# A change to a kernel

A Trainium2 kernel in raw Bass for eight cores. Each change is traced through the code before it is run; then its result is given, and at the end why.

## The inputs

From the reference program:

~~~python
D_MODEL = 1024
BATCH = 4
SEQ = 4096
DEPTH = 2
DEC_BATCH = 128
DEC_SEQ = 4
PAST_LEN = 16384
ATT_HEADS = 8
ATT_KV_HEADS = 2
HEAD_DIM = 64
GROUP = ATT_HEADS // ATT_KV_HEADS
ATT_WIDTH = ATT_HEADS * HEAD_DIM
KV_WIDTH = ATT_KV_HEADS * HEAD_DIM
WINDOW = 128
Q_BLOCK = 128
ROT_DIM = HEAD_DIM // 4
ROPE_THETA = 500000.0
HG_HEADS = 4
HG_DK = 128
HG_DV = 128
HG_KEY_WIDTH = HG_HEADS * HG_DK
HG_VAL_WIDTH = HG_HEADS * HG_DV
HG_CHUNK = 32
MIX_WIDTH = ATT_WIDTH + HG_VAL_WIDTH
IN_WIDTH = ATT_WIDTH + 2 * KV_WIDTH + 2 * HG_KEY_WIDTH + 2 * HG_VAL_WIDTH
D_FF = 4 * D_MODEL
EPS = 1e-6
def setup_inputs(seed: int = 0) -> dict:
    key = jax.random.key(seed)
    ks = jax.random.split(key, 16)
    f32 = jnp.float32
    nrm = lambda k, shape: jax.random.normal(k, shape, dtype=f32)
    return {
        'x_prompt': nrm(ks[0], (BATCH, SEQ, D_MODEL)),
        'x_sample': nrm(ks[1], (DEC_BATCH, DEC_SEQ, D_MODEL)),
        'cache_k': nrm(ks[2], (DEPTH, DEC_BATCH, WINDOW, ATT_KV_HEADS, HEAD_DIM)),
        'cache_v': nrm(ks[3], (DEPTH, DEC_BATCH, WINDOW, ATT_KV_HEADS, HEAD_DIM)),
        'state_hgrn': 0.3 * nrm(ks[4], (DEPTH, DEC_BATCH, HG_HEADS, HG_DK, HG_DV)),
        'attn_norm': 1.0 + 0.02 * nrm(ks[5], (DEPTH, D_MODEL)),
        'w_in': nrm(ks[6], (DEPTH, D_MODEL, IN_WIDTH)) * D_MODEL ** -0.5,
        'att_sinks': 0.5 * nrm(ks[7], (DEPTH, ATT_HEADS)),
        'hgrn_lower_bounds': 0.1 * nrm(ks[8], (DEPTH, HG_KEY_WIDTH)),
        'hgrn_out_norm': 1.0 + 0.02 * nrm(ks[9], (DEPTH, HG_DV)),
        'w_o': nrm(ks[10], (DEPTH, MIX_WIDTH, D_MODEL)) * MIX_WIDTH ** -0.5,
        'mlp_norm': 1.0 + 0.02 * nrm(ks[11], (DEPTH, D_MODEL)),
        'w_up': nrm(ks[12], (DEPTH, D_MODEL, D_FF)) * D_MODEL ** -0.5,
        'w_down': nrm(ks[13], (DEPTH, D_FF, D_MODEL)) * D_FF ** -0.5,
        'final_norm': 1.0 + 0.02 * nrm(ks[14], (D_MODEL,)),
    }
~~~

## The kernel

This version passes the check below. Parts that the changes do not touch are left out, as marked.

~~~python
import numpy as np
from contextlib import ExitStack
import concourse.bass as bass
import concourse.mybir as mybir
from concourse.bass_utils import run_bass_kernel_spmd
F32 = mybir.dt.float32
BF16 = mybir.dt.bfloat16
AF = mybir.ActivationFunctionType
ALU = mybir.AluOpType
AX = mybir.AxisListType
D = 1024
SEQ = 4096
NA = 21
NM = 11
GS = 6
NSMP = 16
PAST = 16384
EPS = 1e-6
# ... lines 19 to 25 stand in the diff
        self.nc = nc
        self.es = es
        self.eng = {'pe': nc.tensor, 'act': nc.scalar, 'dve': nc.vector, 'pool': nc.gpsimd, 'sp': nc.sync}
# ... lines 29 to 31 left out
        self.last_write = {}
# ... lines 33 to 35 left out
    def _wait(self, e, tok):
        key, val = tok
        if self.seen[e].get(key, 0) >= val:
            return
        self.seen[e][key] = val
        self.eng[e].wait_ge(self.semh[key], val)
    def op(self, e, fn, reads=(), writes=(), dma=None):
        deps = []
        for r in reads:
            if r in self.last_write:
                deps.append(self.last_write[r])
        for w in writes:
            rs = self.reads_since.get(w, ())
            if rs:
                deps.extend(rs)
            elif w in self.last_write:
                deps.append(self.last_write[w])
        mx = {}
        for key, val in deps:
            if key == 'pe' and e == 'pe' and dma is None:
                continue
            if val > mx.get(key, 0):
                mx[key] = val
        for key, val in mx.items():
            self._wait(e, (key, val))
        self.nins += 1
        if dma is None:
            self.cnt[e] += 1
            tok = (e, self.cnt[e])
            fn(self.eng[e]).then_inc(self.semh[e], 1)
        else:
            k = 'dma:' + dma
            if k not in self.semh:
                self.semh[k] = self.es.enter_context(self.nc.semaphore('d%d' % len(self.semh)))
            self.dma_cnt[k] = self.dma_cnt.get(k, 0) + 16
            tok = (k, self.dma_cnt[k])
            fn(self.eng[e]).then_inc(self.semh[k], 16)
        for r in reads:
            self.reads_since.setdefault(r, []).append(tok)
        for w in writes:
# ... lines 76 to 81 stand in the diff
        for e in self.ENGS:
            for t in toks:
                self._wait(e, t)
    def emit(self):
        self.barrier()
def bc(ap, axis, shape):
    return ap.unsqueeze(axis).broadcast_to(shape)
def build_program():
    nc = bass.Bass("TRN2", target_bir_lowering=False)
    def din(name, shape, dt=F32):
        return nc.dram_tensor(name, list(shape), dt, kind="ExternalInput").ap()
    def dout(name, shape):
        return nc.dram_tensor(name, list(shape), F32, kind="ExternalOutput").ap()
    def dscr(name, shape):
        return nc.dram_tensor(name, list(shape), F32, kind="Internal").ap()
# ... lines 97 to 99 left out
    ck = din("ck", [2, NSMP, 128, 128])
    cv = din("cv", [2, NSMP, 128, 128])
    st_in = din("st_in", [2, NSMP, 4, 128, 128])
    gains = din("gains", [48, 128])
# ... lines 104 to 113 left out
    c_identb = din("c_identb", [128, 128])
# ... lines 115 to 118 left out
    c_negm = din("c_negm", [128, 3, 128])
    c_mrel = din("c_mrel", [2, 128, 128])
    c_mkd = din("c_mkd", [2, 128, 128])
    c_ma = din("c_ma", [2, 128, 128])
    c_indp = din("c_indp", [128, 16])
    c_inds = din("c_inds", [128, 16])
    c_mc0 = din("c_mc0", [128, 128])
    c_mns = din("c_mns", [128, 128])
# ... lines 127 to 138 left out
    with ExitStack() as es:
# ... lines 140 to 148 left out
        X = [sb("X%d" % i, [128, D]) for i in range(4)]
# ... lines 150 to 156 left out
        negm = sb("negm", [128, 3, 128], BF16)
        mrel = sb("mrel", [128, 2, 128]); mkd = sb("mkd", [128, 2, 128]); ma = sb("ma", [128, 2, 128], BF16)
        indp = sb("indp", [128, 16]); inds = sb("inds", [128, 16])
        mc0 = sb("mc0", [128, 128], BF16); mns = sb("mns", [128, 128], BF16)
# ... lines 161 to 164 left out
        EPS_AP = sb("eps_ap", [128, 1])
        sst_ = sb("sstat", [128, 16])
        ss, rstd, nrstd, dmy = [sst_[:, i:i + 1] for i in range(4)]
# ... lines 168 to 172 left out
        ft = sb("ft", [128, 6 * 512])
        FT = [ft[:, i * 512:(i + 1) * 512] for i in range(6)]
        FK = ['ft%d' % i for i in range(6)]
        qa, e1, qh, fg, kk, cl = FT
        QA, E1, QH, FG, KK, CL = FK
# ... lines 178 to 181 left out
        vaug = [sb("vaug%d" % i, [128, 2, 65], BF16) for i in range(3)]
        pT = [sb("pT%d" % i, [128, 4, 128], BF16) for i in range(2)]
        den = sb("den", [128, 4]); rden = sb("rden", [128, 4])
        mix = sb("mix", [128, D], BF16)
# ... lines 186 to 192 left out
        qeT = tq[:, 0:4, :]; qeTs = tq[:, 4:8, :]; mixT = tq[:]
# ... lines 194 to 197 left out
        S = [sb("S%d" % l, [128, 4, 128]) for l in range(2)]
# ... lines 199 to 202 left out
        FB = [ps("FB0", [128, 512]), ps("FB1", [128, 512])]
        BB = [ps("BB0", [128, 512]), ps("BB1", [128, 512]), ps("BB2", [128, 512])]
        UB = ps("UB", [128, 512])
        DB = [ps("DB0", [128, 512]), ps("DB1", [128, 512])]
        BK = ['BB0', 'BB1', 'BB2']
        P = Prog(nc, es)
# ... lines 209 to 213 left out
        def bfv(bank):
            return bank[:].bitcast(BF16)
        def fb():
            i = nxt('fb')
# ... lines 218 to 225 stand in the diff
                P.op('pool', lambda e: e.dma_start(out=w_o_sb[:, hf * 4:hf * 4 + 4, :], in_=w_o[l][hf * 512:(hf + 1) * 512, :].rearrange("(k p) n -> p k n", p=128)), writes=['w_o%d' % hf], dma='lw_o%d' % hf)
# ... lines 227 to 231 left out
        def load_wd(l, p_, slot):
            wd = ring[slot][1]
            for hf in range(2):
# ... lines 235 to 241 stand in the diff
            P.op('sp', lambda e: e.dma_start(out=t[:], in_=d), writes=[t.name], dma='c%d' % i)
        def load_cs(c0, n):
            P.op('sp', lambda e: e.dma_start(out=cosp[:, 0:n, :], in_=c_cosp[:, c0:c0 + n, :]), writes=['cosp'], dma='l_cos')
            P.op('sp', lambda e: e.dma_start(out=sinp[:, 0:n, :], in_=c_sinp[:, c0:c0 + n, :]), writes=['sinp'], dma='l_sin')
        def load_onb(l):
            P.op('sp', lambda e: e.dma_start(out=onb[:], in_=onorm[l:l + 1, :].partition_broadcast(128)), writes=['onb'], dma='l_onb')
        load_cs(0, NA)
# ... lines 249 to 263 stand in the diff
        P.op('act', lambda e: e.activation(out=lb1[:], in_=lb1[:], func=AF.Exp), reads=['lb1'], writes=['lb1'])
        P.op('dve', lambda e: e.tensor_scalar_add(out=lb1[:], in0=lb1[:], scalar1=1.0), reads=['lb1'], writes=['lb1'])
# ... lines 266 to 284 stand in the diff
            if slot is None:
# ... lines 286 to 288 left out
            def f(e):
                e.activation(out=jk[0:np_], in_=xt.rearrange("p (k t) -> p k t", k=8), func=AF.Square, accum_out=s_[0:np_])
                return e.activation(out=dmy, in_=dmy, func=AF.Copy)
            P.op('act', f, reads=[xkey], writes=jkeys + [sskey, 'dmy'])
            P.op('act', lambda e: e.activation(out=s_[0:np_], in_=s_[0:np_], func=AF.Ln, scale=1.0 / D, bias=EPS_AP[0:np_]), reads=[sskey, 'eps_ap'], writes=[sskey])
# ... lines 294 to 331 left out
        def rotary(src, nh, cos_ap, sin_ap, skey, dst, dkey, perm):
            x1_ = src[:, :, 0:8]; x2_ = src[:, :, 8:16]
            cb = bc(cos_ap, 1, [128, nh, 8]); sn = bc(sin_ap, 1, [128, nh, 8])
# ... lines 335 to 344 left out
        def tr_bf(bank, bkey, srcs, skeys, col0=0):
            def f(e):
                ins = None
                for i, s_ in enumerate(srcs):
                    ins = e.transpose(bfv(bank)[:, col0 + i * 128:col0 + i * 128 + 128], s_, identb[:])
                return ins
            P.op('pe', f, reads=list(skeys) + ['identb'], writes=[bkey])
# ... lines 352 to 361 left out
        def F_tile(t):
            l, sl, par, is_smp, last = t['l'], t['sl'], t['par'], t['smp'], t['last']
# ... lines 364 to 444 left out
        def hg_norm(par):
            po, pk = BB[2], BK[2]
            def fsq(e):
                for h in range(4):
                    e.activation(out=atm[:, h, :], in_=po[:, h * 128:(h + 1) * 128], func=AF.Square, accum_out=sso[:, h:h + 1])
                return e.activation(out=dmy, in_=dmy, func=AF.Copy)
            P.op('act', fsq, reads=[pk], writes=['atm', 'sso', 'dmy'])
            P.op('act', lambda e: e.activation(out=sso[:], in_=sso[:], func=AF.Ln, scale=1.0 / 128.0, bias=EPS_AP[:]), reads=['sso', 'eps_ap'], writes=['sso'])
            P.op('act', lambda e: e.activation(out=rso[:], in_=sso[:], func=AF.Exp, scale=-0.5), reads=['sso'], writes=['rso'])
            def fmx(e):
                ins = None
                for h in range(4):
                    ins = e.scalar_tensor_tensor(out=mix[:, 512 + h * 128:512 + (h + 1) * 128], in0=po[:, h * 128:(h + 1) * 128], scalar=rso[:, h:h + 1],
                                                 in1=gate[par][:, h * 128:(h + 1) * 128], op0=ALU.mult, op1=ALU.mult)
                return ins
# ... lines 460 to 470 stand in the diff
                for hf in range(2):
                    def fw(e):
                        ins = None
                        for kc in range(hf * 4, hf * 4 + 4):
                            ins = e.matmul(bank[:], lhsT=mixT[:, kc, :], rhs=w_o_sb[:, kc, half * 512:(half + 1) * 512], start=(kc == 0), stop=(kc == 7))
# ... lines 476 to 480 left out
            P.op('sp', lambda e: e.dma_start(out=xp[t['g'] * 128:(t['g'] + 1) * 128, :], in_=xt[:]), reads=[xkey], writes=['xp%d' % t['g']], dma='oX%d' % t['xs'])
            ready.add(t['g'])
        def B_tile(t):
# ... lines 484 to 486 left out
            bgc, bgk = bg[par], 'bg%d' % par
            if t['scale_S']:
                P.op('pool', lambda e: e.tensor_scalar(out=S[0][:], in0=S[0][:], scalar1=mB, scalar2=None, op0=ALU.mult), reads=['S0', 'role'], writes=['S0'])
            P.op('pool', lambda e: e.tensor_copy(out=Sp[:], in_=S[0][:]), reads=['S0'], writes=['Sp'])
            tr_bf(BB[0], BK[0], [qe[:, h, :] for h in range(4)], ['qe'])
            P.op('act', lambda e: e.activation(out=qeT.rearrange("p h t -> p (h t)"), in_=bfv(BB[0])[:, 0:512], func=AF.Copy), reads=[BK[0]], writes=['tq0'])
            yield 1
            tr_bf(BB[1], BK[1], [ke[:, h, :] for h in range(4)], ['ke'])
            kev = bfv(BB[1])[:, 0:512].rearrange("p (h c t) -> p h c t", h=4, c=4)
            P.op('dve', lambda e: e.tensor_copy(out=Kc[0], in_=kev[:, :, 0, :]), reads=[BK[1]], writes=['Kc0'])
            for i in range(1, 4):
                c0 = (0, 0, 2, 5)[i]
# ... lines 499 to 506 stand in the diff
                    for i in range(4):
                        ins = e.matmul(BB[0][0:32 * (i + 1), h * 128 + 32 * i:h * 128 + 32 * i + 32], lhsT=Kc[i][:, h, :], rhs=qeT[:, h, 32 * i:32 * i + 32], start=True, stop=True)
                return ins
# ... lines 510 to 515 stand in the diff
                ins = None
                for h in range(4):
                    ins = e.matmul(BB[1][:, h * 128:(h + 1) * 128], lhsT=kd[par][:, h * 128:(h + 1) * 128], rhs=vhc[:, h * 128:(h + 1) * 128], start=True, stop=True)
                return ins
            P.op('pe', fu, reads=['kd%d' % par, vhk], writes=[BK[1]])
            def fupd(e):
                ins = None
                for h in range(4):
                    ins = e.scalar_tensor_tensor(out=S[0][:, h, :], in0=S[0][:, h, :], scalar=bgc[:, h, 13:14], in1=BB[1][:, h * 128:(h + 1) * 128], op0=ALU.mult, op1=ALU.add)
                return ins
            P.op('dve', fupd, reads=['S0', bgk, BK[1]], writes=['S0'])
# ... lines 527 to 542 left out
            for g in range(2):
                for bi, (kp, mk) in enumerate(blocks):
# ... lines 545 to 553 left out
                    def fpv_emit(psi=psi, kp=kp, bi=bi, g=g):
# ... lines 555 to 560 left out
                        P.op('pe', fpv, reads=['pT%d' % psi, 'vaug%d' % kp], writes=[BK[2]])
                        if bi == nb - 1:
                            finish_g(l, g, BB[2], BK[2])
# ... lines 564 to 568 left out
        def fence(a, b):
            P.op('pool', lambda e: e.memset(sst_[:, 10:11], 0.0), reads=[], writes=list(a) + list(b) + ['dmy2'])
        def B_sample(t):
# ... lines 572 to 583 stand in the diff
            P.op('dve', lambda e: e.tensor_copy(out=Kc[3], in_=bfv(BB[1])[:, 0:512].rearrange("p (h t) -> p h t", h=4)), reads=[BK[1]], writes=['Kc3'])
            yield 1
            def fa(e):
                ins = None
                for h in range(4):
                    ins = e.matmul(BB[0][:, h * 128:(h + 1) * 128], lhsT=Kc[3][:, h, :], rhs=qeT[:, h, :], start=True, stop=True)
                return ins
            P.op('pe', fa, reads=['Kc3', 'tq0'], writes=[BK[0]])
            P.op('dve', lambda e: e.tensor_tensor(out=atm[:], in0=BB[0][:].rearrange("p (h t) -> p h t", h=4), in1=bc(ma[:, 1, :], 1, [128, 4, 128]), op=ALU.mult),
                 reads=[BK[0], 'ma'], writes=['atm'])
            def fo(e):
                ins = None
                for h in range(4):
                    ins = e.matmul(BB[2][:, h * 128:(h + 1) * 128], lhsT=atm[:, h, :], rhs=vhc[:, h * 128:(h + 1) * 128], start=(h == 0), stop=False, skip_group_check=True)
                return ins
            P.op('pe', fo, reads=['atm', vhk], writes=[BK[2]])
# ... lines 600 to 606 stand in the diff
                P.op('dve', lambda e: e.memset(pT[i_][:], 0.0), writes=['pT%d' % i_])
            def ld_v(c):
                for g in range(2):
                    P.op('pool', lambda e: e.dma_start(out=vcs[c % 2][:, :, g, 0:64], in_=cv[sl, c * 4:(c + 1) * 4, :, g * 64:(g + 1) * 64].rearrange("j k d -> k j d")),
                         reads=['vcs%d' % (c % 2)] if g else [], writes=['vcs%d' % (c % 2)], dma='l_vc%d_%d' % (c % 2, g))
            def ld_st(j):
                s_ = j % 3
                P.op('sp', lambda e: e.dma_start(out=sst[s_], in_=st_in[sl, j].rearrange("h k v -> k h v")), writes=['sst%d' % s_], dma='l_st%d' % s_)
# ... lines 615 to 617 left out
            ld_st(1)
            yield 1
# ... lines 620 to 626 stand in the diff
                P.op('act', lambda e: e.activation(out=atm[:].rearrange("p h d -> p (h d)"), in_=kd[par][:], func=AF.Copy, scale=inds[:, j:j + 1]), reads=['kd%d' % par, 'inds'], writes=['atm'])
                yield 1
                for g in range(2):
# ... lines 630 to 634 left out
                    P.op('dve', lambda e: e.tensor_tensor(out=psl, in0=psl, in1=bc(mc0[:, j:64:16], 1, [128, 4, 4]), op=ALU.mult), reads=['pT%d' % g, 'mc0'], writes=['pT%d' % g])
# ... lines 636 to 650 left out
                for g in range(2):
                    psl = pT[g][:, :, j:64:16]
                    def fpv(e):
                        ins = None
                        for hh in range(4):
                            ins = e.matmul(BB[g][:, hh * 128:hh * 128 + 65], lhsT=pT[g][:, hh, :], rhs=vcs[c % 2][:, j % 4, g, :], start=(j == 0 and hh == 0), stop=False, skip_group_check=True)
                        return ins
                    P.op('pe', fpv, reads=['pT%d' % g, 'vcs%d' % (c % 2)], writes=[BK[g]])
                    P.op('dve', lambda e: e.memset(psl, 0.0), writes=['pT%d' % g])
                P.op('dve', lambda e: e.tensor_tensor(out=sst[s_], in0=sst[s_], in1=bc(bgc[:, :, j], 2, [128, 4, 128]), op=ALU.mult), reads=['sst%d' % s_, bgk], writes=['sst%d' % s_])
                P.op('dve', lambda e: e.tensor_tensor(out=sst[s_].rearrange("p h d -> p (h d)"), in0=sst[s_].rearrange("p h d -> p (h d)"), in1=bank[:], op=ALU.add), reads=['sst%d' % s_, bkey], writes=['sst%d' % s_])
                P.op('sp', lambda e: e.dma_start(out=ns_s[sl, j].rearrange("h k v -> k h v"), in_=sst[s_]), reads=['sst%d' % s_], dma='o_st%d' % s_)
                if j + 2 < NSMP:
                    ld_st(j + 2)
# ... lines 665 to 670 stand in the diff
                P.op('pe', lambda e: e.matmul(bank[:], lhsT=kT[t['kv']][64 * g:64 * g + 64, :], rhs=qTc[64 * g:64 * g + 64, :, :], start=True, stop=True), reads=['kT%d' % t['kv'], qTk], writes=[bkey])
                P.op('act', lambda e: e.activation(out=pT[g][:].rearrange("p h t -> p (h t)"), in_=bank[:], func=AF.Exp, scale=0.125), reads=[bkey], writes=['pT%d' % g])
                P.op('pool', lambda e: e.tensor_tensor(out=pT[g][:], in0=pT[g][:], in1=bc(mns[:], 1, [128, 4, 128]), op=ALU.mult), reads=['pT%d' % g, 'mns'], writes=['pT%d' % g])
            yield 1
            for g in range(2):
                def fpv(e):
                    ins = None
                    for hh in range(4):
                        ins = e.matmul(BB[g][:, hh * 128:hh * 128 + 65], lhsT=pT[g][:, hh, :], rhs=vaug[t['kv']][:, g, :], start=False, stop=True, skip_group_check=True)
# ... lines 680 to 685 left out
        def K_tile(t):
# ... lines 687 to 695 left out
            if i == NA - 1:
# ... lines 697 to 704 left out
                tr_bf(bank, bkey, [kab[:]], ['kab'])
                P.op('act', lambda e: e.activation(out=kT[t['kv']][:], in_=bfv(bank)[:, 0:128], func=AF.Copy), reads=[bkey], writes=['kT%d' % t['kv']])
# ... lines 707 to 713 left out
            P.op('act', lambda e: e.activation(out=vh[par][:], in_=bank[:], func=AF.Copy, scale=rs), reads=[bkey, rk], writes=['vh%d' % par])
# ... lines 715 to 720 stand in the diff
                ins = None
                for h in range(4):
                    ins = e.matmul(BB[2][:, h * 16:h * 16 + 16], lhsT=fgp[:, h * 128:(h + 1) * 128], rhs=indp[:], start=True, stop=True)
                return ins
            P.op('pe', fbg, reads=[FGp, 'indp'], writes=[BK[2]])
            P.op('act', lambda e: e.activation(out=e1p, in_=BB[par][:], func=AF.Exp), reads=[BK[par]], writes=[E1p])
            P.op('act', lambda e: e.activation(out=bg[par][:], in_=BB[2][:, 0:64].rearrange("p (h c) -> p h c", h=4), func=AF.Exp), reads=[BK[2]], writes=['bg%d' % par])
            P.op('pool', lambda e: e.tensor_tensor(out=kd[par][:], in0=kkp, in1=e1p, op=ALU.mult), reads=[KKp, E1p], writes=['kd%d' % par])
# ... lines 729 to 744 left out
        tiles = []
# ... lines 746 to 764 left out
        for i in range(NA):
            add('T', kv=kvn(), l=0, part=0, i=i, ci=i, par=flip(), pmask=None if i == 0 else 1)
        add('S', kv=kv_[0], l=0, part=0, smp=True, sl=0, par=par_[0], i=NA)
        for i in range(NM):
            add('T', kv=kvn(), l=1, part=1, i=i, ci=i, par=flip(), pmask=2 if i == 0 else 1, scale_S=(i == 0), last=(i == NM - 1))
        for i in range(NA):
            add('K', kv=(kv_[0] + 1) % 3, l=2, part=2, i=i, par=i % 2)
        for i in range(NM):
            add('T', kv=kvn(), l=2, part=3, i=i, ci=i, par=flip(), last=(i == NM - 1))
        add('S', kv=kv_[0], l=2, part=3, smp=True, sl=1, par=par_[0], i=NM)
# ... lines 775 to 781 stand in the diff
        def can_load(t):
            if t['part'] in (0,):
                return True
            if t['part'] == 1:
                return ('x1', t['i']) in stored
            if t['part'] == 2:
                return ('x1', t['i']) in stored
            if t['smp']:
                return ('x1', NA) in stored
            return ('x2', t['i']) in stored
        def load_x(t):
            xs, i = t['xs'], t['i']
            xt, xkey = X[xs], 'X%d' % xs
            dm = 'lX%d' % xs
# ... lines 796 to 801 stand in the diff
                if t['k'] > 0:
                    ld(xt[:], xkey, x_a[i * 128:(i + 1) * 128, :], dm)
            elif t['part'] == 1:
                ld(xt[:], xkey, x_m[i * 128:(i + 1) * 128, :], dm)
                ld(X[3][:], 'X3', x1[i * 128:(i + 1) * 128, :], 'lX3', ['x1_%d' % i])
                P.op('dve', lambda e: e.scalar_tensor_tensor(out=xt[:], in0=X[3][:], scalar=mA, in1=xt[:], op0=ALU.mult, op1=ALU.add), reads=['X3', 'role', xkey], writes=[xkey])
            elif t['part'] == 2:
                ld(xt[:], xkey, x1[i * 128:(i + 1) * 128, :], dm, ['x1_%d' % i])
            else:
                ld(xt[:], xkey, x2[i * 128:(i + 1) * 128, :], dm, ['x2_%d' % i])
                if NM + i < NA:
                    ld(X[3][:], 'X3', x1[(NM + i) * 128:(NM + i + 1) * 128, :], 'lX3', ['x1_%d' % (NM + i)])
                P.op('pool', lambda e: e.tensor_scalar(out=xt[:], in0=xt[:], scalar1=mB, scalar2=None, op0=ALU.mult), reads=['role', xkey], writes=[xkey])
                if NM + i < NA:
                    P.op('dve', lambda e: e.scalar_tensor_tensor(out=xt[:], in0=X[3][:], scalar=mA, in1=xt[:], op0=ALU.mult, op1=ALU.add), reads=['X3', 'role', xkey], writes=[xkey])
        BLOCKED = 'blocked'
        loaded = set()
        def want_x(k):
# ... lines 820 to 825 stand in the diff
                while k not in loaded:
                    want_x(k)
                    if k not in loaded:
                        yield BLOCKED
                t = tiles[k]
                if k > 0 and tiles[k - 1]['part'] != t['part']:
                    if t['part'] == 1:
                        load_cs(NA, NM)
                    elif t['part'] == 2:
                        load_cs(NA + NM, NM)
                        P.op('sp', lambda e: e.dma_start(out=cosp[:, NM, :], in_=c_cosp[:, NA - 1, :]), writes=['cosp'], dma='l_cos2')
                        P.op('sp', lambda e: e.dma_start(out=sinp[:, NM, :], in_=c_sinp[:, NA - 1, :]), writes=['sinp'], dma='l_sin2')
                    if t['part'] in (1, 3):
                        load_onb(t['l'])
                if t['smp']:
                    P.op('sp', lambda e: e.dma_start(out=nk_s[t['sl'], :, 0:124, :], in_=ck[t['sl'], :, 4:128, :]), dma='o_ckc')
# ... lines 842 to 848 stand in the diff
                    load_w_in(tiles[k + 1]['l'], (3, 4, 1, 0, 2, 5) if tiles[k + 1]['kind'] == 'K' else range(6))
# ... lines 850 to 859 stand in the diff
                    kk_ = k
                    while True:
                        if kk_ < n and tiles[kk_]['kind'] == 'K' and (not ks or (len(ks) < 2 and ks[0][1] >= 5)):
                            while kk_ not in loaded:
                                want_x(kk_)
                                if kk_ not in loaded:
                                    yield BLOCKED
                            if kk_ == k:
                                yield from start_F(k)
                            want_x(kk_ + 1)
# ... lines 870 to 873 left out
                        for g_ in list(ks):
                            try:
                                next(g_[0])
                                g_[1] += 1
                                yield
                            except StopIteration:
                                ks.remove(g_)
                    k = kk_
                    kvc = tiles[k]['kv']
                    pv_, kq_ = (kvc + 2) % 3, (kvc + 1) % 3
                    for (a, b_, ka_, kb_) in [(S[0][:].rearrange("p h d -> p (h d)"), S[1][:].rearrange("p h d -> p (h d)"), 'S0', 'S1'),
                                              (kT[pv_][:], kT[kq_][:], 'kT%d' % pv_, 'kT%d' % kq_),
# ... lines 886 to 895 stand in the diff
                    for _ in gb:
                        yield
# ... lines 898 to 903 stand in the diff
                f_done = False
                for nf in gb:
                    yield
                    for _ in range(nf or 0):
                        if f_done:
                            break
                        try:
                            r = next(gf)
                            yield r
                        except StopIteration:
# ... lines 914 to 956 left out
        def mlp():
            for gi, grp in enumerate(GROUPS):
# ... lines 959 to 963 left out
                for p_ in range(NPASS + 1):
                    for ci, ch in enumerate(chunks):
                        if p_ == NPASS and ci > 0:
                            break
                        ups, downs = [], []
                        if p_ == 0:
                            for slot in ch:
                                t = grp[slot]
                                while t['g'] not in ready:
                                    yield BLOCKED
                                if (gi, slot) not in done_pro:
                                    while slot in wait_fin:
# ... lines 976 to 986 stand in the diff
                            c0 = ch[0] * 128
                            ntok = sum(rows(grp[s_]) for s_ in ch)
                            ui = nxt('u')
                            hk = ['hm%d' % s_ for s_ in ch]
                            for fc in range(4):
                                def up(fc=fc, slot_w=slot_w, ui=ui, c0=c0, ntok=ntok, hk=hk):
# ... lines 993 to 1034 left out
                        iu = idn = 0
                        while iu < nu or idn < nd:
# ... lines 1037 to 1048 stand in the diff
                                ng, np2 = nq // NPASS, nq % NPASS
                                if ng < len(GROUPS):
                                    load_wd(GROUPS[ng][0]['l'], np2, nq % 2)
                        prev = (ch, slot_w, ui, p_, gi) if p_ < NPASS else None
# ... lines 1053 to 1058 left out
        def try_pro(gi, slot):
            if gi + 1 >= len(GROUPS) or slot >= len(GROUPS[gi + 1]):
                return
            t = GROUPS[gi + 1][slot]
# ... lines 1063 to 1065 left out
            done_pro.add((gi + 1, slot))
            later(4, ld)
            later(9, st)
            wait_pro.add((gi + 1, slot))
# ... lines 1070 to 1104 stand in the diff
    return nc
def _consts(role):
    c = {}
    c['c_identf'] = np.eye(128, dtype=np.float32)
    c['c_identb'] = np.eye(128, dtype=np.float32)
# ... lines 1110 to 1113 left out
    mid = list(range(NM)) if role == 0 else list(range(NA, 32))
    order = list(range(NA)) + mid + ([min(NM + i, 31) for i in range(NM)] if role == 0 else mid)
# ... lines 1116 to 1157 left out
    mns = (same_s & (tt[:, None] <= tt[None, :])).astype(np.float32)
# ... lines 1159 to 1161 left out
def kernel(x_prompt, x_sample, cache_k, cache_v, state_hgrn, attn_norm, w_in, att_sinks,
# ... lines 1163 to 1172 left out
    for role in range(2):
        ls = [0, 1 - role, 1]
        gains = np.concatenate([attn_norm[ls].reshape(24, 128), mlp_norm[ls].reshape(24, 128)], axis=0)
# ... lines 1176 to 1185 left out
    for c in range(8):
        sl = slice(c * NSMP, (c + 1) * NSMP)
# ... lines 1188 to 1208 left out
~~~

## The check

Each version is built for the chip and then run in the instruction-level simulator with its race detector on. The run must end, and the outputs must be finite and agree with the reference within bounds. A version can fail by a data race, a semaphore race, a deadlock, NaN or inf, wrong values, a read of memory that it has not written, or a refusal by the build. The simulator fills memory that was never written with NaN and refuses most reads of bytes that still belong to an earlier tile.

## Change 1, to the kernel above

~~~diff
--- before.py
+++ after.py
@@ -19,7 +19,6 @@
 INW = 2816
 DFF = 4096
 NPASS = 8
-MIX_RATE = 1.1
 class Prog:
     ENGS = ('pe', 'act', 'dve', 'pool', 'sp')
     def __init__(self, nc, es):
@@ -76,6 +75,10 @@
             self.last_write[w] = tok
             self.reads_since[w] = []
         return tok
+    def wait_for(self, e, keys):
+        for r in keys:
+            if r in self.last_write:
+                self._wait(e, self.last_write[r])
     def barrier(self, skip=()):
         toks = [(k, v) for k, v in self.dma_cnt.items() if not any(k.startswith('dma:' + s) for s in skip)] + \
                [(k, self.cnt[k]) for k in self.ENGS if self.cnt[k]]
@@ -218,8 +221,11 @@
             return FB[i], 'FB%d' % i
         WGRP = [(0, 512), (512, 768), (768, 1280), (1280, 1792), (1792, 2304), (2304, 2816)]
         def load_w_in(l, order=range(6)):
-            for gi in order:
+            order = list(order)
+            for n_, gi in enumerate(order):
                 c0, c1 = WGRP[gi]
+                if n_ >= 2:
+                    P.wait_for('pool', ['w_in_g%d' % order[n_ - 2]])
                 P.op('pool', lambda e: e.dma_start(out=w_in_sb[:, :, c0:c1], in_=w_in[l][:, c0:c1].rearrange("(k p) n -> p k n", p=128)), writes=['w_in_g%d' % gi], dma='lw_in%d' % gi)
         def load_w_o(l):
             for hf in range(2):
@@ -235,7 +241,18 @@
                 P.op('pool', lambda e: e.dma_start(out=wd[:, hf * 2:hf * 2 + 2, :], in_=w_dn[l][p_ * 512 + hf * 256: p_ * 512 + (hf + 1) * 256, :].rearrange("(k p) n -> p k n", p=128)),
                      writes=['wd%d_%d' % (slot, hf)], dma='lrd%d_%d' % (slot, hf))
         P.op('sp', lambda e: e.dma_start(out=X[0][:], in_=x_a[0:128, :]), writes=['X0'], dma='lX0')
+        P.op('pool', lambda e: e.dma_start(out=identb[:], in_=c_identb), writes=['identb'], dma='cb0')
+        P.op('pool', lambda e: e.memset(dmy, 0.0), writes=['dmy'])
+        P.op('pool', lambda e: e.memset(EPS_AP[:], EPS), writes=['eps_ap'])
+        P.op('pool', lambda e: e.dma_start(out=negm[:], in_=c_negm), writes=['negm'], dma='cb1')
+        P.op('pool', lambda e: e.dma_start(out=ma[:], in_=c_ma.rearrange("a p n -> p a n")), writes=['ma'], dma='cb9')
+        for i in range(3):
+            P.op('pool', lambda e: e.memset(vaug[i][:], 1.0), writes=['vaug%d' % i])
+        for l in range(2):
+            P.op('pool', lambda e: e.memset(S[l][:], 0.0), writes=['S%d' % l])
         load_w_in(0)
+        gstage = ft[0:48, 1024:1152]
+        P.op('sp', lambda e: e.dma_start(out=gstage, in_=gains), writes=[QH], dma='c19')
         cl_list = [(identf, c_identf), (coss, c_coss), (sins, c_sins),
                    (indp, c_indp), (inds, c_inds), (role, c_role)]
         for i, (t, d) in enumerate(cl_list):
@@ -249,15 +266,9 @@
         load_onb(0)
         P.op('sp', lambda e: e.dma_start(out=mrel[:], in_=c_mrel.rearrange("a p n -> p a n")), writes=['mrel'], dma='c20')
         P.op('sp', lambda e: e.dma_start(out=mkd[:], in_=c_mkd.rearrange("a p n -> p a n")), writes=['mkd'], dma='c21')
-        cb_list = [(identb, c_identb), (negm, c_negm), (mc0, c_mc0), (mns, c_mns)]
-        for i, (t, d) in enumerate(cb_list):
-            P.op('pool', lambda e: e.dma_start(out=t[:], in_=d), writes=[t.name], dma='cb%d' % i)
-        P.op('pool', lambda e: e.dma_start(out=ma[:], in_=c_ma.rearrange("a p n -> p a n")), writes=['ma'], dma='cb9')
         P.op('sp', lambda e: e.dma_start(out=esink[:].rearrange("p l h -> p (l h)"), in_=sinks.rearrange("l h -> (l h)").unsqueeze(0).partition_broadcast(128)), writes=['esink'], dma='c11')
-        gstage = ft[0:48, 1024:1152]
         lbr = ft[:, 0:1024].rearrange("p (l c) -> p l c", l=2)
         P.op('sp', lambda e: e.dma_start(out=ft[:, 0:1024], in_=lbraw.rearrange("l c -> (l c)").unsqueeze(0).partition_broadcast(128)), writes=[QA, E1], dma='c12')
-        P.op('sp', lambda e: e.dma_start(out=gstage, in_=gains), writes=[QH], dma='c19')
         P.op('sp', lambda e: e.dma_start(out=fing[:], in_=fin_g.partition_broadcast(128)), writes=['fing'], dma='c10')
         P.op('act', lambda e: e.activation(out=esink[:], in_=esink[:], func=AF.Exp), reads=['esink'], writes=['esink'])
         P.op('dve', lambda e: e.tensor_tensor(out=lb1[:], in0=lbr[:, 0, :], in1=lbr[:, 1, :], op=ALU.subtract), reads=[QA, E1], writes=['lb1'])
@@ -266,19 +277,18 @@
         P.op('dve', lambda e: e.reciprocal(out=lb1[:], in_=lb1[:]), reads=['lb1'], writes=['lb1'])
         P.op('pe', lambda e: e.transpose(FB[0][:, 0:48], gstage, identf[0:48, 0:48]), reads=[QH, 'identf'], writes=['FB0'])
         P.op('dve', lambda e: e.tensor_copy(out=gT[:], in_=FB[0][:, 0:48]), reads=['FB0'], writes=['gT'])
-        P.op('pool', lambda e: e.memset(dmy, 0.0), writes=['dmy'])
-        P.op('pool', lambda e: e.memset(EPS_AP[:], EPS), writes=['eps_ap'])
-        for i in range(3):
-            P.op('pool', lambda e: e.memset(vaug[i][:], 1.0), writes=['vaug%d' % i])
-        for l in range(2):
-            P.op('pool', lambda e: e.memset(S[l][:], 0.0), writes=['S%d' % l])
         for i, b in enumerate(BB):
             P.op('dve', lambda e: e.memset(b[:], 0.0), writes=[BK[i]])
+        P.wait_for('pool', ['w_in_g4'])
         load_w_o(0)
+        P.wait_for('pool', ['w_in_g5'])
         load_wu(0, 0, 0)
         load_wd(0, 0, 0)
+        P.wait_for('pool', ['w_o1'])
         load_wu(0, 1, 1)
         load_wd(0, 1, 1)
+        for i, (t, d) in enumerate([(mc0, c_mc0), (mns, c_mns)]):
+            P.op('pool', lambda e: e.dma_start(out=t[:], in_=d), writes=[t.name], dma='cb%d' % (i + 2))
         mA, mB = role[:, 0:1], role[:, 1:2]
         def stats(xt, xkey, out_r, out_key, np_, neg=None, sq=None, sskey='ss', ssap=None, slot=None):
             s_ = ss if ssap is None else ssap
@@ -460,11 +470,12 @@
             P.op('dve', fmx, reads=[pk, 'rso', 'gate%d' % par], writes=['mixh'])
         def out_proj(t):
             xt, xkey = X[t['xs']], 'X%d' % t['xs']
+            tr_bf(BB[1], BK[1], [mix[:, i * 128:(i + 1) * 128] for i in range(4, 8)], ['mixh'])
+            P.op('dve', lambda e: e.tensor_copy(out=mixT[:, 4:8, :].rearrange("p k t -> p (k t)"), in_=bfv(BB[1])[:, 0:512]), reads=[BK[1]], writes=['tq1'])
+            yield 1
             tr_bf(BB[0], BK[0], [mix[:, i * 128:(i + 1) * 128] for i in range(4)], ['mixa'])
             P.op('act', lambda e: e.activation(out=mixT[:, 0:4, :].rearrange("p k t -> p (k t)"), in_=bfv(BB[0])[:, 0:512], func=AF.Copy), reads=[BK[0]], writes=['tq0'])
             yield 1
-            tr_bf(BB[1], BK[1], [mix[:, i * 128:(i + 1) * 128] for i in range(4, 8)], ['mixh'])
-            P.op('dve', lambda e: e.tensor_copy(out=mixT[:, 4:8, :].rearrange("p k t -> p (k t)"), in_=bfv(BB[1])[:, 0:512]), reads=[BK[1]], writes=['tq1'])
             yield 1
             for half in range(2):
                 bank, bkey = (BB[2], BK[2]) if half == 0 else (BB[0], BK[0])
@@ -499,8 +510,7 @@
                 P.op('dve', lambda e: e.tensor_tensor(out=Kc[i].rearrange("p h (c t) -> p h c t", t=32), in0=kev[:, :, 0:i + 1, :],
                                                       in1=bc(bgc[:, :, c0:c0 + i + 1], 3, [128, 4, i + 1, 32]), op=ALU.mult), reads=[BK[1], bgk], writes=['Kc%d' % i])
             yield 1
-            P.op('dve', lambda e: e.tensor_tensor(out=qeTs.rearrange("p h (c t) -> p h c t", c=4), in0=qeT.rearrange("p h (c t) -> p h c t", c=4),
-                                                  in1=bc(bgc[:, :, 9:13], 3, [128, 4, 4, 32]), op=ALU.mult), reads=['tq0', bgk], writes=['tq1'])
+            yield 1
             def fa(e):
                 ins = None
                 for h in range(4):
@@ -510,6 +520,8 @@
             P.op('pe', fa, reads=['Kc0', 'Kc1', 'Kc2', 'Kc3', 'tq0'], writes=[BK[0]])
             P.op('dve', lambda e: e.tensor_tensor(out=atm[:], in0=BB[0][:].rearrange("p (h t) -> p h t", h=4), in1=bc(ma[:, 0, :], 1, [128, 4, 128]), op=ALU.mult),
                  reads=[BK[0], 'ma'], writes=['atm'])
+            P.op('dve', lambda e: e.tensor_tensor(out=qeTs.rearrange("p h (c t) -> p h c t", c=4), in0=qeT.rearrange("p h (c t) -> p h c t", c=4),
+                                                  in1=bc(bgc[:, :, 9:13], 3, [128, 4, 4, 32]), op=ALU.mult), reads=['tq0', bgk], writes=['tq1'])
             yield 1
             vhc, vhk = vh[par], 'vh%d' % par
             def fu(e):
@@ -572,12 +584,12 @@
             l, sl, par = t['l'], t['sl'], t['par']
             bgc, bgk, vhc, vhk = bg[par], 'bg%d' % par, vh[par], 'vh%d' % par
             qTc, qTk = qT[par], 'qT%d' % par
-            kcsA = ft[:, 0:1024].bitcast(BF16).rearrange("p (j d) -> p j d", j=NSMP)
+            kcsA = X[3][:].bitcast(BF16).rearrange("p (j d) -> p j d", j=NSMP)
             sst = [FT[2 + i].rearrange("p (h d) -> p h d", h=4) for i in range(3)]
             sbf = [cl[:, i * 256:(i + 1) * 256].bitcast(BF16).rearrange("p (h d) -> p h d", h=4) for i in range(2)]
             vcs = [KC[:, i * 520:(i + 1) * 520].rearrange("p (j g d) -> p j g d", j=4, g=2) for i in range(2)]
             qeTm = [Sp[:, :, i * 64:(i + 1) * 64] for i in range(2)]
-            SK = ['sst0', 'sst1', 'sst2', 'sbf0', 'sbf1', 'kcsA', 'vcs0', 'vcs1', 'qeTm0', 'qeTm1']
+            SK = ['sst0', 'sst1', 'sst2', 'sbf0', 'sbf1', 'vcs0', 'vcs1', 'qeTm0', 'qeTm1']
             tr_bf(BB[0], BK[0], [qe[:, h, :] for h in range(4)], ['qe'])
             P.op('act', lambda e: e.activation(out=qeT.rearrange("p h t -> p (h t)"), in_=bfv(BB[0])[:, 0:512], func=AF.Copy), reads=[BK[0]], writes=['tq0'])
             tr_bf(BB[1], BK[1], [ke[:, h, :] for h in range(4)], ['ke'])
@@ -600,7 +612,6 @@
             yield 1
             FTS = FK + ['Kc0', 'Kc1', 'Kc2', 'Kc3', 'Sp']
             fence(FTS, SK)
-            P.op('pool', lambda e: e.dma_start(out=kcsA, in_=ck[sl].rearrange("j k d -> k j d")), writes=['kcsA'], dma='l_kc')
             P.op('pool', lambda e: e.memset(KC[:, 0:1040], 1.0), writes=['vcs0', 'vcs1'])
             P.op('dve', lambda e: e.memset(Sp[:], 0.0), writes=['qeTm0', 'qeTm1'])
             for i_ in range(2):
@@ -620,7 +631,7 @@
             for j in range(NSMP):
                 c, s_, q_ = j // 4, j % 3, j % 2
                 bank, bkey = fb()
-                tr_bf(bank, bkey, [kcsA[:, j, :]], ['kcsA'])
+                tr_bf(bank, bkey, [kcsA[:, j, :]], ['X3'])
                 P.op('act', lambda e: e.activation(out=kcT[q_], in_=bfv(bank)[:, 0:128], func=AF.Copy), reads=[bkey], writes=[KCT[q_]])
                 P.op('dve', lambda e: e.tensor_copy(out=sbf[q_], in_=sst[s_]), reads=['sst%d' % s_], writes=['sbf%d' % q_])
                 P.op('dve', lambda e: e.tensor_copy(out=qeTm[q_][:, :, j:64:16], in_=qeT[:, :, j:64:16]), reads=['tq0'], writes=['qeTm%d' % q_])
@@ -665,6 +676,7 @@
                 if j % 4 == 3 and c + 2 < 4:
                     ld_v(c + 2)
                 yield 1
+            want_x(t['k'] + 1)
             hg_norm(par)
             for g in range(2):
                 bank, bkey = fb()
@@ -715,6 +727,7 @@
             lb_ops(kkp, KKp, fgp, FGp, e1p, E1p, False)
             yield
             P.op('act', lambda e: e.activation(out=fgp, in_=fgp, func=AF.Ln), reads=[FGp], writes=[FGp])
+            yield
             yield
             P.op('pe', lambda e: e.matmul(BB[par][:], lhsT=mkd[:, 0, :], rhs=fgp, start=True, stop=True), reads=['mkd', FGp], writes=[BK[par]])
             def fbg(e):
@@ -775,7 +788,7 @@
         GROUPS = []
         gtile = [t for t in tiles if t['kind'] != 'K']
         o = 0
-        for n in (4, 6, 6, 6, 6, 5, 6, 6):
+        for n in (2, 3, 5, 6, 6, 6, 5, 6, 6):
             GROUPS.append(gtile[o:o + n])
             o += n
         assert o == len(gtile)
@@ -796,6 +809,7 @@
             def ld(dst, key, src, dma, rk=()):
                 P.op('sp', lambda e: e.dma_start(out=dst, in_=src), reads=list(rk), writes=[key], dma=dma)
             if t['smp']:
+                P.op('pool', lambda e: e.dma_start(out=X[3][:].bitcast(BF16).rearrange("p (j d) -> p j d", j=NSMP), in_=ck[t['sl']].rearrange("j k d -> k j d")), writes=['X3'], dma='l_kc')
                 P.op('dve', lambda e: e.memset(xt[64:128, :], 0.0), writes=[xkey])
                 ld(xt[0:64, :], xkey, x_smp if t['part'] == 0 else x1[NA * 128:NA * 128 + 64, :], dm, [] if t['part'] == 0 else ['x1_%d' % NA])
             elif t['part'] == 0:
@@ -820,6 +834,9 @@
             if k < len(tiles) and k not in loaded and can_load(tiles[k]):
                 loaded.add(k)
                 load_x(tiles[k])
+        RATE = {0: 0.62, 1: 0.6, 3: 0.8, 4: 0.45}
+        RATE_K, RATE_S, RATE_F = 0.85, 1.8, 1.8
+        rate = [0.0]
         def mixer():
             n = len(tiles)
             def start_F(k):
@@ -842,7 +859,8 @@
                     P.op('sp', lambda e: e.dma_start(out=nv_s[t['sl'], :, 0:124, :], in_=cv[t['sl'], :, 4:128, :]), dma='o_cvc')
             def Fg(k):
                 yield from start_F(k)
-                want_x(k + 1)
+                if not tiles[k]['smp']:
+                    want_x(k + 1)
                 yield from F_tile(tiles[k])
             def switch_w(k):
                 if k + 1 < n and tiles[k + 1]['l'] != tiles[k]['l']:
@@ -850,10 +868,12 @@
             def switch_o(k):
                 if k + 1 < n and tiles[k + 1]['l'] != tiles[k]['l']:
                     load_w_o(tiles[k + 1]['l'])
+            rate[0] = 0.0
             yield from Fg(0)
             k = 0
             while k < n:
                 t = tiles[k]
+                rate[0] = RATE_K if t['kind'] == 'K' else RATE_S if t['smp'] else RATE[4 if t['part'] == 3 and t['i'] > 5 else t['part']]
                 nx = tiles[k + 1] if k + 1 < n else None
                 if t['kind'] == 'K':
                     ks = []
@@ -886,10 +906,13 @@
                                               (vaug[pv_][:].rearrange("p h d -> p (h d)"), vaug[kq_][:].rearrange("p h d -> p (h d)"), 'vaug%d' % pv_, 'vaug%d' % kq_)]:
                         P.op('dve', lambda e: e.tensor_scalar_mul(out=a, in0=a, scalar1=mA), reads=[ka_, 'role'], writes=[ka_])
                         P.op('dve', lambda e: e.scalar_tensor_tensor(out=a, in0=b_, scalar=mB, in1=a, op0=ALU.mult, op1=ALU.add), reads=[ka_, kb_, 'role'], writes=[ka_])
+                    rate[0] = RATE_F
                     yield from Fg(k)
                     continue
                 gb = B_sample(t) if t['smp'] else B_tile(t)
                 alone = t['smp'] or nx is None or nx['kind'] == 'K' or nx['l'] != t['l']
+                if alone and not t['smp']:
+                    rate[0] = RATE_S
                 if k + 1 < n:
                     switch_w(k)
                 if alone:
@@ -898,6 +921,7 @@
                     switch_o(k)
                     k += 1
                     if nx is not None and nx['kind'] != 'K':
+                        rate[0] = RATE_F
                         yield from Fg(k)
                     continue
                 gf = Fg(k + 1)
@@ -976,11 +1000,11 @@
                                         later_q.pop(0)[1]()
                                     for f_ in prologue(t, slot):
                                         f_()
-                                        yield
+                                        yield 0.5
                                     done_pro.add((gi, slot))
                             while any((gi, slot) in wait_pro for slot in ch):
                                 later_q.pop(0)[1]()
-                                yield
+                                yield 0.5
                         if p_ < NPASS:
                             q = state['q']
                             slot_w = q % 2
@@ -1037,12 +1061,14 @@
                             if iu < nu and (idn >= nd or iu * max(nd, 1) <= idn * nu):
                                 ups[iu]()
                                 iu += 1
+                                us = 1.4 * ntok / 384
                             else:
                                 downs[idn]()
                                 idn += 1
+                                us = 0.9
                             state['blk'] += 1
                             run_later()
-                            yield
+                            yield us
                         if p_ < NPASS and ci == 0:
                             nq = state['q'] + 1
                             if nq >= 2:
@@ -1070,35 +1096,32 @@
             later(10, lambda: (tr(), wait_pro.discard((gi + 1, slot))))
         gm, gl_ = mixer(), mlp()
         m_on = l_on = True
-        acc = 0.0
+        debt = 0.0
         stall = 0
-        RATIO = MIX_RATE
         while m_on or l_on:
             moved = False
-            if l_on:
-                try:
-                    r = next(gl_)
-                    if r != BLOCKED:
-                        moved = True
-                        acc += RATIO
-                    else:
-                        acc = max(acc, 1.0)
-                except StopIteration:
-                    l_on = False
-            if not l_on:
-                acc = 1.0
-            while acc >= 1.0 and m_on:
-                acc -= 1.0
+            if m_on:
                 try:
                     r = next(gm)
                     if r == BLOCKED:
-                        acc = min(acc, 0.0)
-                        break
-                    moved = True
+                        debt = max(debt, 0.1)
+                    else:
+                        moved = True
+                        debt += rate[0]
                 except StopIteration:
                     m_on = False
             if not m_on:
-                acc = 0.0
+                debt = 1.0
+            while debt > 0 and l_on:
+                try:
+                    r = next(gl_)
+                    if r == BLOCKED:
+                        debt = 0.0
+                        break
+                    moved = True
+                    debt -= r
+                except StopIteration:
+                    l_on = False
             stall = 0 if moved else stall + 1
             assert stall < 50
         P.emit()
~~~

### Trace

**Step 1. Hunks in order.**
- `MIX_RATE` goes. `Prog.wait_for` is added and emits waits only.
- `load_w_in` makes `pool` wait for the group two places back. It touches `w_in_g*` and semaphores `dma:lw_in*`.
- Startup moves identb, negm, ma, the memsets of dmy, EPS_AP, vaug and S, and the gstage load. mc0 and mns come after the ring loads. Three waits are put around the w_o and ring loads.
- `out_proj` does mixh/BB1/tq1 first, then mixa/BB0/tq0, with one more yield.
- `B_tile` moves the `qeTs` product after the `atm` product, with one yield more before `fa`.
- `B_sample` places `kcsA` in X[3] under key `X3`, loaded in `load_x`. `want_x(k+1)` moves behind the sample loop.
- `K_tile` gains one yield.
- `GROUPS` becomes (2,3,5,6,6,6,5,6,6).
- `rate`, `RATE` and a debt scheduler replace the ratio. The MLP yields costs.

**Step 2. wait_for.** Can a wait name a value that never comes? It takes `self.last_write[r]`, a token already emitted. In `load_w_in(0)`, n_=2 waits for g0 at 16, n_=3 for g1, and n_=5 for g3. In the K order (3,4,1,0,2,5), n_=2 waits for g3 and n_=5 for g0. Each group has its own semaphore, and each wait follows its DMA on `pool`. That DMA's own waits name tokens emitted earlier, so no cycle can form. The full count also proves landing, since the Trainium skill's DMA page makes the full increment, not the queue order, the completion signal. The waits on `w_in_g4`, `w_in_g5` and `w_o1` all follow the loads of those names.

**Step 3. Startup keys.** Does the gains load collide with anything? `gstage = ft[0:48, 1024:1152]` is inside FT[2], under key QH, and the later lbraw load fills ft[:, 0:1024] under QA and E1. The bytes are disjoint. The PE transpose reads QH and `identf`, and both are written before it. Semaphore `c19` is not one of c0 to c5. mc0 and mns receive cb2 and cb3, and identb and negm keep cb0 and cb1, so none is shared. The casting DMAs (F32 DRAM to BF16 tiles) stay on `pool`, where the DMA page requires casts to be. `ma` keeps its rearranged source. S, vaug, dmy and EPS_AP are memset before any reader in program order, and their keys produce the waits.

**Step 4. out_proj.** Could `mixh` be missing when it is read first? The sample path calls `hg_norm(par)` before its final attention. In the old order only a yield of the same generator stood between the two transposes, so no producer of mixh could have run there. The DVE copy carries `tq1` and the ACT copy carries `tq0`. The `fw` dependency list is left out, but the halves of mixT and their keys are unchanged. BB0 is reused for half 1 only after ACT has read it, a reader that is recorded.

**Step 5. qeTs.** The old order wrote tq1 before `fa`; the new one writes it after `atm`. `fa` reads Kc0 to Kc3 and tq0, not tq1. The consumer of tq1 stands in left-out lines after `fupd`, behind this new write. `bgc[:, :, 9:13]` belongs to bg[par], while the interleaved F tile uses the flipped par. tq0 stays intact until out_proj. The extra yield gives the next F more steps, but qe and ke were already transposed before it. Whether F keeps an FB bank across a yield is in left-out lines.

**Step 6. kcsA in X[3].** Size: 1024 fp32 is 4096 bytes, and 16*128 bf16 is 4096 bytes, so it fits exactly. Who writes it before the first read? `load_x` with `t['smp']` emits the `pool` DMA with `writes=['X3']`, and `tr_bf(..., ['X3'])` waits on it. `start_F` guarantees that the load was emitted.

Can another load take X3 in between? X3 is staging for part 1 and for part 3 with NM+i < 21, so i = 0 to 9. For the first sample, the next tile is part 1, i=0, and would write X3. `Fg` now skips `want_x(k + 1)` for a sample, and the call stands after j=15. There the DMA sees 16 PE readers under X3 and waits for the last. For the second sample, i=10 uses no staging. The i=9 DVE read of X3 is recorded, so the ck load waits for it. After the last sample, k+1 equals len(tiles) and `if k < len(tiles)` closes it.

Tiles' own xs cannot be 3 in part 1 without destroying `xt` there; part 1 uses X[3] beside xt. Semaphore `l_kc` is used twice, and its first value is consumed long before the second use.

**Step 7. The fence.** `kcsA` left SK. ft[:, 0:1024] is no longer aliased in the sample, while sst0 to sst2 still cover FT[2..4] and sbf covers cl. The remaining aliases are fenced as before.

**Step 8. K_tile.** Two K generators run with the second starting once the first has made 5 steps. `fgp`, `kkp`, `e1p`, `vh`, `kd`, `bg` and `BB[par]` go by par. A third starts only after one ends, so equal par never overlaps. BB[2] is written by `fbg` and read by the `bg` exp with no yield between, so the shift is harmless there. FB use in the unprinted lines cannot be checked.

**Step 9. Groups.** New sum: 2+3+5+6+6+6+5+6+6 = 45. Tiles: 21+1+11+11+1 = 45. The first five sum to 22, then 11, then 12, so each group stays in one layer, which `GROUPS[ng][0]['l']` needs.

Does one chunk suffice, where old groups had at least 4 tiles? At pass p, chunk 0 emits the last downs of pass p-1 before loading the wd tile of slot (q+1)%2. With one chunk those are all the downs of that slot. At p_=8 the last downs run before the next group's pass 0 refills slot 1. Slots beyond a smaller group's size take the p_==0 prologue path, as 4 to 6 did. The chunk construction is left out, so its handling of 2 or 3 is not visible.

**Step 10. Scheduler.** Mixer BLOCKED gives debt 0.1, and the MLP runs one step. MLP BLOCKED clears debt, and the mixer runs next. Can both block? Part 1 tile i needs x1 i from groups 0 to 3, done before group 5. Part 3 tile 0 needs x2_0 from group 5; group 8 needs x2 from group 6, with group 7 between. Part 2 needs x1_20 from group 4, which is done by then.

`debt -= r` needs a number. The printed yields give 0.5, `us` or BLOCKED, and `us` is set in both branches. RATE has 0, 1, 3 and 4, and part 2 is kind K, so no key is missing. The waits between engines still come from the `op` keys.

**Step 11. Weighing.** No printed line gives a fault. The riskiest new access is the cached-key tile in X[3], closed by the `if not tiles[k]['smp']` guard and the recorded X3 readers. What remains is the chunk code for small groups and banks held across shifted yields, both unseen. The forecast is that the version passes.

Verdict before the run: it passes the check (chance of passing: 82 in 100).

### Result

The version passed the check. It also gave the right result on a Trainium2 chip.

## Why change 1 passed

A near version produced NaN or inf:

~~~text
NonfiniteError: FB0 has 35 nan elements, 0.213623046875%
~~~

From that version to this one:

~~~diff
--- before.py
+++ after.py
@@ -677,4 +677,5 @@
                     ld_v(c + 2)
                 yield 1
+            want_x(t['k'] + 1)
             hg_norm(par)
             for g in range(2):
@@ -859,5 +860,6 @@
             def Fg(k):
                 yield from start_F(k)
-                want_x(k + 1)
+                if not tiles[k]['smp']:
+                    want_x(k + 1)
                 yield from F_tile(tiles[k])
             def switch_w(k):
~~~

The easiest place to break is the cached-key tile in `X[3]`. The DMA in `load_x` fills it under key `X3`, and the loop of `B_sample` reads it 16 times through `tr_bf(bank, bkey, [kcsA[:, j, :]], ['X3'])`. The tile after the first sample is part 1, i=0, and its `load_x` stages fp32 data with `ld(X[3][:], 'X3', x1[i * 128:(i + 1) * 128, :], ...)`.

Two lines keep that load behind the last read: `if not tiles[k]['smp']:` in `Fg`, and `want_x(t['k'] + 1)` after the loop.

The near version issued it in `Fg`, before any of those reads. The keys order every access, so no race arises; the contents are wrong. The transposes then take fp32 bytes as BF16. Half of the elements are low halves of fp32 words, and about 1 in 256 such patterns has all exponent bits set. The message fits: 35 elements at 0.213623046875% means 16384, which is 128 × 128, one transposed key block; half of that over 256 is 32. The bank is `FB0`, a destination of that transpose. The message names no instruction, so this one is likely.

The rule comes from the code: `op` orders accesses by program order and cannot tell which contents a reader wants.

The trace in hindsight. The forecast was right. Step 6 decided it: it asked whether another load takes X3 before the 16 reads, named part 1, i=0 as the one, and closed it with both lines by which the near version differs. Recounted: 2048 BF16 and 1024 fp32 elements are both 4096 bytes; NM+i < 21 gives i = 0 to 9; the groups sum to 45, with 22, 11 and 12 per part. 

Steps 5 and 8 (banks across yields), step 9 (chunks of small groups) and step 6 (which `xs` a tile gets) rested on left-out lines. The pass settles these doubts for this schedule in the simulator, and the chip run gave right values.

To carry over. When a buffer moves into a tile that a prefetch also uses for staging, list every load under that key and check that none is issued between the fill and the last read; dependency keys order such a load but do not stop it from replacing the contents.
